# Placement of the three PSUM side-clearing memsets in the prompt block inversion, and the PE waits on them

A Trainium2 kernel in raw Bass, reviewed for correctness before it was run.

## The reference

~~~python
import jax, jax.numpy as jnp
from jax import lax
import numpy as np
D_MODEL = 1024
BATCH = 1
SEQ = 2048
DEPTH = 1
DEC_BATCH = 8
DEC_SEQ = 4
PAST_LEN = 16384
PAGE_SIZE = 128
MIX_W = D_MODEL
H_GLA = 4
DV_GLA = MIX_W // 2 // H_GLA
DK_GLA = DV_GLA // 2
GLA_RANK = 16
GLA_TAU = 16.0
H_GDN = 4
DK_GDN = MIX_W // 2 // H_GDN
DV_GDN = DK_GDN
GDN_CONV_W = 4
D_FF = ((8 * D_MODEL // 3) + 127) // 128 * 128
FFN_CONV_W = 3
CHUNK = 32
EPS = 1e-6
GLA_QK = H_GLA * DK_GLA
GLA_V = H_GLA * DV_GLA
GDN_QK = H_GDN * DK_GDN
GDN_V = H_GDN * DV_GDN
GDN_CONV_C = 2 * GDN_QK + GDN_V
IN_SIZES = [GLA_QK, GLA_QK, GLA_V, GLA_V, GLA_RANK, GDN_CONV_C, GDN_V, H_GDN, H_GDN]
N_IN = sum(IN_SIZES)
IN_IDX = list(np.cumsum(IN_SIZES)[:-1].tolist())
kernel_name = "hymba_gla_gdn_convffn_step"
def rmsnorm(x, g):
    xf = x.astype(jnp.float32)
    y = xf * lax.rsqrt(jnp.mean(xf * xf, axis=-1, keepdims=True) + EPS) * g.astype(jnp.float32)
    return y.astype(x.dtype)
def l2norm(x):
    xf = x.astype(jnp.float32)
    return xf * lax.rsqrt(jnp.sum(xf * xf, axis=-1, keepdims=True) + EPS)
def causal_dwconv(x, buf, w):
    W = w.shape[0]
    C = x.shape[-1]
    xc = jnp.concatenate([buf.astype(x.dtype), x], axis=1)
    y = lax.conv_general_dilated(xc, w[:, None, :].astype(x.dtype), (1,), 'VALID',
                                 dimension_numbers=('NWC', 'WIO', 'NWC'),
                                 feature_group_count=C)
    return y, xc[:, xc.shape[1] - (W - 1):]
def to_chunks(a):
    B, T = a.shape[0], a.shape[1]
    pad = (-T) % CHUNK
    a = jnp.pad(a, [(0, 0), (0, pad)] + [(0, 0)] * (a.ndim - 2))
    nc = (T + pad) // CHUNK
    a = a.reshape((B, nc, CHUNK) + a.shape[2:])
    perm = (1, 0, 3, 2) + tuple(range(4, a.ndim))
    return a.transpose(perm)
def from_chunks(o, T):
    nc, B, H, C, dv = o.shape
    return o.transpose(1, 0, 3, 2, 4).reshape(B, nc * C, H, dv)[:, :T]
def gla_chunked(q, k, v, log_a, h0):
    T = q.shape[1]
    f32 = jnp.float32
    qc, kc, vc, ac = (to_chunks(t.astype(f32)) for t in (q, k, v, log_a))
    incl = jnp.tril(jnp.ones((CHUNK, CHUNK), bool))
    def step(h, inp):
        qi, ki, vi, ai = inp
        b = jnp.cumsum(ai, axis=-2)
        diff = b[..., :, None, :] - b[..., None, :, :]
        decay = jnp.exp(jnp.where(incl[:, :, None], diff, -jnp.inf))
        attn = jnp.einsum('bhid,bhjd,bhijd->bhij', qi, ki, decay)
        o = (jnp.einsum('bhij,bhjv->bhiv', attn, vi)
             + jnp.einsum('bhid,bhdv->bhiv', qi * jnp.exp(b), h))
        b_last = b[..., -1:, :]
        h_new = (jnp.exp(b_last)[..., 0, :, None] * h
                 + jnp.einsum('bhjd,bhjv->bhdv', ki * jnp.exp(b_last - b), vi))
        return h_new, o
    h_fin, o = lax.scan(step, h0.astype(f32), (qc, kc, vc, ac))
    return from_chunks(o, T), h_fin
def gdn_chunked(q, k, v, g, beta, h0):
    T = q.shape[1]
    f32 = jnp.float32
    qc, kc, vc, gc, bc = (to_chunks(t.astype(f32)) for t in (q, k, v, g, beta))
    incl = jnp.tril(jnp.ones((CHUNK, CHUNK), bool))
    strict = jnp.tril(jnp.ones((CHUNK, CHUNK), bool), -1)
    eye = jnp.eye(CHUNK, dtype=f32)
    def step(h, inp):
        qi, ki, vi, gi, bi = inp
        G = jnp.cumsum(gi, axis=-1)
        diff = G[..., :, None] - G[..., None, :]
        decay = jnp.exp(jnp.where(incl, diff, -jnp.inf))
        kk = jnp.einsum('bhid,bhjd->bhij', ki, ki)
        L = jnp.where(strict, bi[..., :, None] * kk * decay, 0.0)
        eG = jnp.exp(G)[..., None]
        rhs = bi[..., None] * (vi - eG * jnp.einsum('bhid,bhdv->bhiv', ki, h))
        U = lax.linalg.triangular_solve(L + eye, rhs, left_side=True, lower=True,
                                        unit_diagonal=True)
        qk = jnp.einsum('bhid,bhjd->bhij', qi, ki) * decay
        o = eG * jnp.einsum('bhid,bhdv->bhiv', qi, h) + jnp.einsum('bhij,bhjv->bhiv', qk, U)
        G_last = G[..., -1:]
        h_new = (jnp.exp(G_last)[..., None] * h
                 + jnp.einsum('bhjd,bhjv->bhdv', ki * jnp.exp(G_last - G)[..., None], U))
        return h_new, o
    h_fin, o = lax.scan(step, h0.astype(f32), (qc, kc, vc, gc, bc))
    return from_chunks(o, T), h_fin
def trunk(x, st_gla, st_gdn, st_conv, st_ffn, params):
    (norm1_g, w_in, gla_w_a2, gla_b_a, gla_norm_g, gdn_conv_w, gdn_a_log, gdn_dt_bias,
     gdn_norm_g, w_out, norm2_g, w_up, ffn_conv_w, w_down, norm_f_g) = params
    B, T = x.shape[0], x.shape[1]
    dt = x.dtype
    n_gla, n_gdn, n_conv, n_ffn = [], [], [], []
    for l in range(DEPTH):
        hn = rmsnorm(x, norm1_g[l])
        proj = hn @ w_in[l]
        q_a, k_a, v_a, gate_a, low_a, qkv_b, z_b, beta_b, dec_b = jnp.split(proj, IN_IDX, axis=-1)
        q = q_a.reshape(B, T, H_GLA, DK_GLA) * (DK_GLA ** -0.5)
        k = k_a.reshape(B, T, H_GLA, DK_GLA)
        v = v_a.reshape(B, T, H_GLA, DV_GLA)
        log_a = jax.nn.log_sigmoid((low_a @ gla_w_a2[l] + gla_b_a[l]).astype(jnp.float32)) / GLA_TAU
        o_a, h_a = gla_chunked(q, k, v, log_a.reshape(B, T, H_GLA, DK_GLA), st_gla[l])
        o_a = rmsnorm(o_a.astype(dt), gla_norm_g[l]) * jax.nn.silu(gate_a.reshape(B, T, H_GLA, DV_GLA))
        qkv, conv_new = causal_dwconv(qkv_b, st_conv[l], gdn_conv_w[l])
        qkv = jax.nn.silu(qkv)
        qd, kd, vd = jnp.split(qkv, [GDN_QK, 2 * GDN_QK], axis=-1)
        qd = l2norm(qd.reshape(B, T, H_GDN, DK_GDN)) * (DK_GDN ** -0.5)
        kd = l2norm(kd.reshape(B, T, H_GDN, DK_GDN))
        vd = vd.reshape(B, T, H_GDN, DV_GDN)
        g = -jnp.exp(gdn_a_log[l].astype(jnp.float32)) * jax.nn.softplus(
            dec_b.astype(jnp.float32) + gdn_dt_bias[l].astype(jnp.float32))
        beta = jax.nn.sigmoid(beta_b.astype(jnp.float32))
        o_b, h_b = gdn_chunked(qd, kd, vd, g, beta, st_gdn[l])
        o_b = rmsnorm(o_b.astype(dt), gdn_norm_g[l]) * jax.nn.silu(z_b.reshape(B, T, H_GDN, DV_GDN))
        mix = jnp.concatenate([o_a.reshape(B, T, GLA_V), o_b.reshape(B, T, GDN_V)], axis=-1)
        x = x + mix @ w_out[l]
        hn2 = rmsnorm(x, norm2_g[l])
        up, ffn_new = causal_dwconv(hn2 @ w_up[l], st_ffn[l], ffn_conv_w[l])
        a_f, b_f = jnp.split(up, [D_FF], axis=-1)
        x = x + (jax.nn.silu(a_f) * b_f) @ w_down[l]
        n_gla.append(h_a.astype(st_gla.dtype))
        n_gdn.append(h_b.astype(st_gdn.dtype))
        n_conv.append(conv_new.astype(st_conv.dtype))
        n_ffn.append(ffn_new.astype(st_ffn.dtype))
    y = rmsnorm(x, norm_f_g)
    return y, jnp.stack(n_gla), jnp.stack(n_gdn), jnp.stack(n_conv), jnp.stack(n_ffn)
def setup_inputs(seed: int = 0) -> dict:
    key = jax.random.key(seed)
    ks = jax.random.split(key, 24)
    nrm = jax.random.normal
    f32 = jnp.float32
    dt_min, dt_max = 0.001, 0.1
    dt0 = jnp.exp(jax.random.uniform(ks[13], (DEPTH, H_GDN), f32) * (np.log(dt_max) - np.log(dt_min)) + np.log(dt_min))
    return {
        "x_prompt": nrm(ks[0], (BATCH, SEQ, D_MODEL), f32),
        "x_sample": nrm(ks[1], (DEC_BATCH, DEC_SEQ, D_MODEL), f32),
        "state_gla": 0.3 * nrm(ks[2], (DEPTH, DEC_BATCH, H_GLA, DK_GLA, DV_GLA), f32),
        "state_gdn": 0.1 * nrm(ks[3], (DEPTH, DEC_BATCH, H_GDN, DK_GDN, DV_GDN), f32),
        "state_gdn_conv": nrm(ks[4], (DEPTH, DEC_BATCH, GDN_CONV_W - 1, GDN_CONV_C), f32),
        "state_ffn_conv": nrm(ks[5], (DEPTH, DEC_BATCH, FFN_CONV_W - 1, 2 * D_FF), f32),
        "norm1_g": 1.0 + 0.02 * nrm(ks[6], (DEPTH, D_MODEL), f32),
        "w_in": nrm(ks[7], (DEPTH, D_MODEL, N_IN), f32) * D_MODEL ** -0.5,
        "gla_w_a2": nrm(ks[8], (DEPTH, GLA_RANK, GLA_QK), f32) * GLA_RANK ** -0.5,
        "gla_b_a": 0.1 * nrm(ks[9], (DEPTH, GLA_QK), f32),
        "gla_norm_g": 1.0 + 0.02 * nrm(ks[10], (DEPTH, DV_GLA), f32),
        "gdn_conv_w": nrm(ks[11], (DEPTH, GDN_CONV_W, GDN_CONV_C), f32) * GDN_CONV_W ** -0.5,
        "gdn_a_log": jnp.log(jax.random.uniform(ks[12], (DEPTH, H_GDN), f32, 1.0, 16.0)),
        "gdn_dt_bias": dt0 + jnp.log(-jnp.expm1(-dt0)),
        "gdn_norm_g": 1.0 + 0.02 * nrm(ks[14], (DEPTH, DV_GDN), f32),
        "w_out": nrm(ks[15], (DEPTH, MIX_W, D_MODEL), f32) * MIX_W ** -0.5,
        "norm2_g": 1.0 + 0.02 * nrm(ks[16], (DEPTH, D_MODEL), f32),
        "w_up": nrm(ks[17], (DEPTH, D_MODEL, 2 * D_FF), f32) * D_MODEL ** -0.5,
        "ffn_conv_w": nrm(ks[18], (DEPTH, FFN_CONV_W, 2 * D_FF), f32) * FFN_CONV_W ** -0.5,
        "w_down": nrm(ks[19], (DEPTH, D_FF, D_MODEL), f32) * D_FF ** -0.5,
        "norm_f_g": 1.0 + 0.02 * nrm(ks[20], (D_MODEL,), f32),
    }
def reference(x_prompt, x_sample, state_gla, state_gdn, state_gdn_conv, state_ffn_conv,
              norm1_g, w_in, gla_w_a2, gla_b_a, gla_norm_g, gdn_conv_w, gdn_a_log, gdn_dt_bias,
              gdn_norm_g, w_out, norm2_g, w_up, ffn_conv_w, w_down, norm_f_g):
    params = (norm1_g, w_in, gla_w_a2, gla_b_a, gla_norm_g, gdn_conv_w, gdn_a_log, gdn_dt_bias,
              gdn_norm_g, w_out, norm2_g, w_up, ffn_conv_w, w_down, norm_f_g)
    Bp = x_prompt.shape[0]
    dt = x_prompt.dtype
    z_gla = jnp.zeros((DEPTH, Bp) + state_gla.shape[2:], state_gla.dtype)
    z_gdn = jnp.zeros((DEPTH, Bp) + state_gdn.shape[2:], state_gdn.dtype)
    z_conv = jnp.zeros((DEPTH, Bp) + state_gdn_conv.shape[2:], dt)
    z_ffn = jnp.zeros((DEPTH, Bp) + state_ffn_conv.shape[2:], dt)
    y_prompt, p_gla, p_gdn, p_conv, p_ffn = trunk(x_prompt, z_gla, z_gdn, z_conv, z_ffn, params)
    y_sample, s_gla, s_gdn, s_conv, s_ffn = trunk(x_sample, state_gla, state_gdn, state_gdn_conv,
                                                  state_ffn_conv, params)
    return (y_prompt, y_sample, p_gla, p_gdn, p_conv, p_ffn, s_gla, s_gdn, s_conv, s_ffn)
_drawn_inputs = setup_inputs
def setup_inputs(seed=0):
    import zlib
    import numpy as np
    out = dict(_drawn_inputs(seed))
    spreads = {}
    factors = {'gla_norm_g': 6.229, 'gdn_norm_g': 7.196, 'norm2_g': 2.864, 'norm_f_g': 2.95}
    for name, (base, spread) in spreads.items():
        noise = np.random.default_rng([zlib.crc32(name.encode()), seed]).standard_normal(out[name].shape)
        drawn = base * np.exp(spread * noise) if base else spread * noise
        out[name] = __import__('jax').numpy.asarray(drawn.astype(out[name].dtype))
    for name, factor in factors.items():
        out[name] = (out[name] * factor).astype(out[name].dtype)
    return out
~~~

## The kernel before

This version passed the check below.

Parts that the change does not touch are left out, as marked.

~~~python
import math
from contextlib import ExitStack
from functools import partial
from itertools import product as every
import concourse.bass as bass
from concourse import mybir
F32 = mybir.dt.float32
I32 = mybir.dt.int32
ALU = mybir.AluOpType
ACT = mybir.ActivationFunctionType
AX_X = mybir.AxisListType.X
D = 1024
T = 2048
NB, TS = 8, 4
S = NB * TS
C = 128
TILES = T // C
KT = D // C
H = 4
DKA, DV = 64, 128
RANK = 16
QKV = 3 * H * DV
CT = QKV // C
NIN = 3608
GROUPS = 8
PARTS = 4 * GROUPS
GW = NIN // GROUPS
O_QA, O_VA, O_GA, O_LOW, O_QKV, O_Z, O_BETA, O_DEC = 0, 512, 1024, 1536, 1552, 3088, 3600, 3604
EPS = 1e-6
ABS_BITS = 0x7FFFFFFF
SPANS = [64, 32, 16, 8, 4, 2, 1]
NL = len(SPANS)
SAMPLE_LEVELS = [NL - 2, NL - 1]
E_LAST, E_ZERO = NL, NL + 1
LN_AND_EXP = "natural_log_exp_and_others"
NE = NL + 2
ROUND = 3
ROUNDS = (NL + ROUND) // ROUND
DFF = 2816
FT = DFF // C
ALL = T + S
UB = 5
UW = ALL // UB
YT = TILES + 1
A_MQ_GLA, A_MV_GLA, A_TAPS, A_WU, A_X = 9216, 10240, 10752, 11588, 14080
B11, B21, B22, T1, T2, T3, T4 = range(7)
X_PARTS = ((0, 0, B11), (1, 0, B21), (0, 1, T3), (1, 1, B22))
# ... lines 48 to 55 left out
def mixers(nc, arena, s_states_out, x_prompt, x_sample, x_t, state_gla, state_gdn, state_conv, norm1_g, w_in, w_a2, b_a,
           gla_g, conv_w, a_log, dt_bias, gdn_g, w_out, norm2_g, resid, hn_t,
           gla_p, gdn_p, conv_p, conv_s, w_up, ffn_taps):
    with ExitStack() as ctx:
        def sb(name, shape, dt=F32):
            return ctx.enter_context(nc.sbuf_tensor(name, shape, dt))
        bank = [ctx.enter_context(nc.psum_tensor(f"mixer_bank{i}", [C, 512], F32)) for i in range(8)]
# ... lines 63 to 162 left out
        def sem(name):
            taken.append(ctx.enter_context(nc.semaphore(name)))
# ... lines 165 to 293 left out
        s_held = sem("held")
        s_sides_cleared = sem("sides_cleared")
        s_mv_made = sem("mv_made")
        s_mq_made = sem("mq_made")
# ... lines 298 to 487 left out
        def _(gp):
# ... lines 489 to 529 left out
            def mixer(t, n, sample, out):
                N = S if sample else C
# ... lines 532 to 584 left out
        def _(pe):
# ... lines 586 to 664 left out
            def mixer(t, n, sample, fill, turn_y, following):
                N = S if sample else C
# ... lines 667 to 721 left out
                            x = pe.matmul(out, ke[r, l, g, keys], qe[r, l, g, queries], start=True, stop=True)
                    if a % ROUND == ROUND - 1 or l == NL:
                        x.then_inc(s_at_done, 1)
                fill(9 if sample else 16, 18)
                pe.wait_ge(s_conv_sq, n)
                for p in range(2):
                    if sample:
                        for h in range(H):
                            x = pe.matmul(heads(3 + p)[:, h, 0:N], ones[:, :], th_s[:, 4 * p + h, :],
                                          start=True, stop=True)
                    else:
                        x = pe.matmul(bank[3 + p][:, :], ones[:, :],
                                      th[:, 4 * p:4 * p + 4, :].rearrange("p h i -> p (h i)"),
                                      start=True, stop=True)
                x.then_inc(s_sums_done, 1)
                fill(18, 20)
                pe.wait_ge(s_gcol_out, n)
                for g in range(2):
                    x = pe.transpose(bank[6][0:N, 256 + g * C:256 + (g + 1) * C], kl[:, g, 0:N], ident[:, :])
                x.then_inc(s_kl_turned, 1)
                pe.wait_ge(s_norm_ln, n)
                for h in range(H):
                    x = pe.transpose(heads(4)[0:N, h, :], cv[:, 8 + h, 0:N], ident[:, :])
                x.then_inc(s_v_turned, 1)
                def gla_out():
                    pe.wait_ge(s_va_copied, n)
                    pe.wait_ge(s_at_level, (NL + 1) * t + len(levels) + 1)
                    pe.wait_ge(s_ked_out, n)
                    pe.wait_ge(s_sg_new, t)
                    for h in range(H):
                        pe.matmul(heads(6)[0:N, h, :], at[0:N, h % 2, h // 2, 0:N], va[0:N, h, :],
                                  start=True, stop=False)
                        x = pe.matmul(heads(6)[0:N, h, :], q0[:, h // 2, 0:N], hgla[:, h, :],
                                      start=False, stop=True)
                    x.then_inc(s_og_done, 1)
                def sample_gla_out(part):
                    if part == 0:
                        pe.wait_ge(s_ked_out, n)
                        pe.wait_ge(s_gla_loaded, 16 * H)
                        pe.wait_ge(s_masked_qk, 1)
                    for b in range(2 * part, 2 * part + 2):
                        for h in range(H):
                            pe.matmul(strip(6, h), mq_gla[:, h, b, :], hs_gla[:, h // 2, b, :],
                                      start=(b == 0), stop=False)
                    if part == 3:
                        pe.wait_ge(s_va_copied, n)
                        pe.wait_ge(s_at_level, (NL + 1) * t + len(levels) + 1)
                        for h in range(H):
                            x = pe.matmul(strip(6, h), at[0:S, h % 2, h // 2, 0:S], va[0:S, h, :],
                                          start=False, stop=True)
                        x.then_inc(s_og_done, 1)
                fill(20, 21)
                if not sample:
                    gla_out()
                pe.wait_ge(s_qk_normed, n)
                for h in range(H):
                    x = pe.transpose(heads(3)[0:N, h, :], cv[:, 4 + h, 0:N], ident[:, :])
                x.then_inc(s_k_turned, 1)
                for h in range(H):
                    x = pe.matmul(heads(5)[0:N, h, 0:N], cv[:, 4 + h, 0:N], cv[:, 4 + h, 0:N],
                                  start=True, stop=True)
                x.then_inc(s_kk_done, 1)
                for h in range(H):
                    x = pe.matmul(heads(7)[0:N, h, 0:N], cv[:, 4 + h, 0:N], cv[:, h, 0:N],
                                  start=True, stop=True)
                x.then_inc(s_qk_done, 1)
                fill(21, 22)
                if sample:
                    turn_y()
                if not sample:
                    pe.wait_ge(s_ab_made, n)
                    for h in range(H):
                        x = pe.matmul(heads(7)[:, h, :], ked[:, h // 2 * C:h // 2 * C + C], va[:, h, :],
                                      start=True, stop=True)
                    x.then_inc(s_sg_done, 1)
                pe.wait_ge(s_kb_made, n)
                pe.wait_ge(s_vb_made, n)
                def turn_mixed(g):
                    pe.wait_ge(s_o_gated, 2 * t + g + 1)
                    if not sample and g == 0:
                        pe.wait_ge(s_sg_new, n)
                    for h in range(H):
                        x = pe.transpose(heads(7 - 2 * g)[:, h, 0:N], osq[g][0:N, h, :], ident[0:N, 0:N])
                    x.then_inc(s_mix_turned, 1)
                def block_products(a, l, out, left, right, r, N):
                    if N < C or not 0 < a < NL - 1:
                        return pe.matmul(packed(out[:, 0:N // 2], l), left[:, 0:N], blocks(right[:, 0:N], l, r),
                                         start=True, stop=True)
                    width = max(S, 2 * SPANS[l])
                    for b in range(0, N, width):
                        k = slice(b, b + width)
                        x = pe.matmul(packed(out[k, b // 2:(b + width) // 2], l), left[:, k], blocks(right[:, k], l, r),
                                      start=True, stop=True)
                    return x
                for a, l in enumerate(reversed(levels)):
                    new = pp[a % 2]
                    if a == 5:
                        turn_mixed(0)
                    if a == 1 and not sample:
                        pe.wait_ge(s_sides_cleared, 2 * n)
                    pe.wait_ge(s_ltm_made, NL * t + a + 1)
                    pe.wait_ge(s_xi_new, (NL - 1) * t + a)
                    for h in range(H):
                        if a:
                            x = block_products(a, l, heads(5)[0:N, h], ltm[0:N, h], xi[0:N, h], 0, N)
                        else:
                            x = pe.transpose(heads(5)[0:N, h, 0:N], ltm[0:N, h, 0:N], ident[0:N, 0:N])
                    x.then_inc(s_p_done, 1)
                    if a == NL - 1:
                        for h in range(H):
                            x = pe.transpose(heads(4)[0:N, h, 0:N], xi[0:N, h, 0:N], ident[0:N, 0:N])
                        x.then_inc(s_xi_turned, 1)
                    if a == 1 and not sample:
                        turn_y()
                    else:
                        fill(22 + 2 * a, 23 + 2 * a)
                    if sample:
                        sample_gla_out(2 * a)
                    last = a == len(levels) - 1
                    pe.wait_ge(s_p_out, NL * t + a + 1)
                    turned_later = a == NL - 2
                    if not turned_later:
                        pe.wait_ge(s_pp_cleared, (NL - 1) * t + a + (a < NL - 1))
                    pe.wait_ge(s_xit_new, NL * t + a)
                    if 0 < a and not last:
                        for h in range(H):
                            x = block_products(a, l, heads(3)[0:N, h], xit[0:N, h], new[0:N, h], 0, N)
                    if turned_later:
                        x.then_inc(s_dx_done, 1)
                        fill(23 + 2 * a, 24 + 2 * a)
                        continue
                    for h in range(H):
                        if a:
                            x = block_products(a, l, heads(4)[0:N, h], new[0:N, h], xit[0:N, h], 1, N)
                        else:
                            x = pe.transpose(heads(4)[0:N, h, 0:N], new[0:N, h, 0:N], ident[0:N, 0:N])
                    x.then_inc(s_dx_done, 1)
                    fill(22 + 2 * a if a == 1 and not sample else 23 + 2 * a, 24 + 2 * a)
                    if sample:
                        sample_gla_out(2 * a + 1)
                inv_done = NL * t + len(levels)
                pe.wait_ge(s_xit_new, inv_done)
                for h in range(H):
                    x = pe.matmul(heads(5)[:, h, 0:N], kb[0:N, h, :], xit[0:N, h, 0:N], start=True, stop=True)
                x.then_inc(s_wt_done, 1)
                fill(36, 37)
                pe.wait_ge(s_wt_out, n)
                pe.wait_ge(s_egrow_made, n)
                pe.wait_ge(s_dmin_made, n)
                if sample:
                    pe.wait_ge(s_masked_w, 1)
                else:
                    pe.wait_ge(s_sd_new, t)
                for h in range(H):
                    if sample:
                        pe.matmul(strip(2, h), xit[0:N, h, 0:N], vb[0:N, h, :], start=True, stop=False)
                    else:
                        pe.matmul(heads(2)[0:N, h, :], xit[0:N, h, 0:N], vb[0:N, h, :], start=True, stop=False)
                        x = pe.matmul(heads(2)[0:N, h, :], wt[:, h, 0:N], hgdn[:, h, :],
                                      start=False, stop=True)
                if sample:
                    pe.wait_ge(s_st_loaded, 16 * H)
                    for b, h in every(range(NB), range(H)):
                        x = pe.matmul(strip(2, h), mw_gdn[:, h, b, :], hs_gdn[:, h, b, :],
                                      start=False, stop=(b == NB - 1))
                x.then_inc(s_u_done, 1)
                fill(37, 38)
                def add_gla(first, last):
                    for pos in range(first, last):
                        g, q = divmod(pos, 2)
                        if pos >= 2:
                            pe.wait_ge(s_sg_new, TILES + pos - 1)
                        for e in range(2):
                            h = 2 * g + e
                            part = (mv_gla[3 + q] if h == 3 else mv_gla[h][:, 4 * q:4 * q + 4, :])
                            x = pe.matmul(bank[(4, 1)[pos % 2]][64 * e:64 * e + 64, :],
                                          ked[0:S, g * C + 64 * e:g * C + 64 * e + 64], part, start=True, stop=True)
                        x.then_inc(s_sg_done, 1)
                if sample:
                    pe.wait_ge(s_mv_made, 1)
                    pe.wait_ge(s_hs_made, TILES)
                    add_gla(0, 2)
                    pe.wait_ge(s_mq_made, 1)
                    for b, h in every(range(NB), range(H)):
                        pe.matmul(strip(3, h), mq_gdn[:, h, b, :], hs_gdn[:, h, b, :], start=(b == 0), stop=False)
                pe.wait_ge(s_xi_new, (NL - 1) * t + len(levels) - 1)
                pe.wait_ge(s_u_out, n)
                pe.wait_ge(s_ab_made, n)
                pe.wait_ge(s_qg_made, n)
                if not sample:
                    for h in range(H):
                        x = pe.matmul(heads(4)[:, h, :], kh[:, h, :], uu[:, h, :], start=True, stop=True)
                    x.then_inc(s_sd_done, 1)
                for h in range(H):
                    if sample:
                        x = pe.matmul(strip(3, h), ab[0:N, h, 0:N], uu[0:N, h, :], start=False, stop=True)
                        continue
                    pe.matmul(heads(3)[0:N, h, :], cv[:, h, 0:N], hgdn[:, h, :], start=True, stop=False)
                    x = pe.matmul(heads(3)[0:N, h, :], ab[0:N, h, 0:N], uu[0:N, h, :], start=False, stop=True)
                x.then_inc(s_od_done, 1)
                fill(38, 40)
                if not sample:
                    following()
                    turn_mixed(1)
                    return
                turn_mixed(0)
                add_gla(2, 4)
                def add_gdn(q):
                    for b, h in every(range(4), range(H)):
                        r = slice(S * h, S * h + S)
                        x = pe.matmul(heads((2, 4, 6, 7)[h])[:, b, :], mk_gdn[r, 4 * q + b, :], uu_s[r, :],
                                      start=True, stop=True)
                    x.then_inc(s_sd_done, 1)
                pe.wait_ge(s_masked_k, 1)
                pe.wait_ge(s_us_out, 1)
                pe.wait_ge(s_mix_out, 2 * t + 1)
                pe.wait_ge(s_sg_new, TILES + 3)
                add_gdn(0)
                pe.wait_ge(s_hs_made, TILES)
                project_sample_out(0, 8)
                turn_mixed(1)
                pe.wait_ge(s_mix_out, 2 * n)
                project_sample_out(8, 16)
                pe.wait_ge(s_sd_new, TILES + H)
                add_gdn(1)
            pe.wait_ge(s_ident_made, 2)
            pe.wait_ge(s_at_cleared, 1)
# ... lines 949 to 991 left out
        def _(act):
# ... lines 993 to 1026 left out
            def mixer(t, n, sample, out, fill, front):
                N = S if sample else C
# ... lines 1029 to 1240 left out
        def _(dve):
# ... lines 1242 to 1269 left out
            def mixer(t, n, sample, out, front):
                N = S if sample else C
# ... lines 1272 to 1408 left out
                                                 in1=cv[:, 4 * p:4 * p + 4, 0:N], op0=ALU.add, op1=ALU.mult)
                x.then_inc(s_conv_silu, 1)
                dve.wait_ge(s_egrow_made, n)
                dve.wait_ge(s_lt_made, t)
                dve.wait_ge(s_dti_made, t)
                for h in range(H):
                    x = dve.tensor_scalar(dtt[0:N, h, 0:N], heads(2)[0:N, h, 0:N], gcol[0:N, h:h + 1], 0.0,
                                          ALU.subtract, ALU.min)
                x.then_inc(s_dmin_made, 1)
                dve.wait_ge(s_eg_made, n)
                dve.wait_ge(s_kb_made, t)
                dve.scalar_tensor_tensor(out=begcol[0:N, :], in0=egcol[0:N, :], scalar=-1.0,
                                         in1=nbeta[0:N, :], op0=ALU.mult, op1=ALU.mult)\
                    .then_inc(s_beg_made, 1)
                dve.wait_ge(s_dtt_made, n)
                dve.wait_ge(s_ab_made, t)
                m_ = (incl_s if sample else incl)[0:N, 0:N]
                dve.tensor_tensor(dti[0:N, :, 0:N], dtt[0:N, :, 0:N],
                                  m_.unsqueeze(1).to_broadcast([N, H, N]), ALU.mult)\
                    .then_inc(s_dti_made, 1)
                if sample:
                    dve.memset(at[0:S, :, :, 0:S], 0.0).then_inc(s_at_cleared, 1)
                    dve.wait_ge(s_at_cleared, 2)
                if sample:
                    turn_levels(0, len(levels))
                    evacuate_out(t, 0, C)
                    evacuate_out(t, 1, C)
                turn_levels(len(levels) if sample else 6, NL + 1)
                dve.wait_ge(s_norm_rs, n)
                for p in range(2):
                    x = dve.tensor_tensor(cv[:, 4 * p:4 * p + 4, 0:N], cv[:, 4 * p:4 * p + 4, 0:N],
                                          tq[:, 4 * p:4 * p + 4, 0:N], ALU.mult)
                x.then_inc(s_qk_normed, 1)
                dve.wait_ge(s_k_turned, n)
                dve.wait_ge(s_beg_made, n)
                dve.wait_ge(s_wt_done, t)
                dve.tensor_tensor(kb[0:N, :, :], heads(3)[0:N, :, :],
                                  begcol[0:N, :].unsqueeze(2).to_broadcast([N, H, DV]), ALU.mult)\
                    .then_inc(s_kb_made, 1)
                if sample:
                    for h in range(H):
                        x = dve.tensor_scalar(kh_s[S * h:S * h + S, :], heads(3)[0:S, h, :], gdec[0:S, h:h + 1], None,
                                              ALU.mult)
                    x.then_inc(s_kh_made, 1)
                else:
                    dve.wait_ge(s_sd_done, t)
                    dve.tensor_tensor(kh[0:N, :, :], heads(3)[0:N, :, :],
                                      gdec[0:N, :].unsqueeze(2).to_broadcast([N, H, DV]), ALU.mult)\
                        .then_inc(s_kh_made, 1)
                dve.wait_ge(s_v_turned, n)
                dve.wait_ge(s_betas_made, n)
                dve.tensor_tensor(vb[0:N, :, :], heads(4)[0:N, :, :],
                                  hbeta[0:N, :].unsqueeze(2).to_broadcast([N, H, DV]), ALU.mult)\
                    .then_inc(s_vb_made, 1)
                dve.wait_ge(s_kk_done, n)
                dve.wait_ge(s_ltm_made, NL * t)
                dve.tensor_tensor(lt[0:N, :, 0:N], heads(5)[0:N, :, 0:N], dtt[0:N, :, 0:N], ALU.mult)\
                    .then_inc(s_lt_made, 1)
                dve.wait_ge(s_qk_done, n)
                dve.wait_ge(s_dti_made, n)
                dve.tensor_tensor(ab[0:N, :, 0:N], heads(7)[0:N, :, 0:N], dti[0:N, :, 0:N], ALU.mult)\
                    .then_inc(s_ab_made, 1)
                dve.wait_ge(s_egrow_made, n)
                dve.tensor_tensor(cv[:, 0:4, 0:N], cv[:, 0:4, 0:N], egrow[:, :, 0:N], ALU.mult)\
                    .then_inc(s_qg_made, 1)
                if sample:
                    dve.wait_ge(s_hs_cleared, 1)
                    for h in range(H):
                        r = slice(64 * (h % 2), 64 * (h % 2) + 64)
                        x = dve.tensor_tensor(mq_gla[r, h, :, :], cols_s[r, :, :],
                                              q0[r, h // 2, 0:S].unsqueeze(1).to_broadcast([64, NB, S]), ALU.mult)
                    x.then_inc(s_masked_qk, 1)
                def keep_gla():
                    dve.wait_ge(s_sg_done, n)
                    for h in range(H):
                        r = slice(64 * (h % 2), 64 * (h % 2) + 64)
                        x = dve.scalar_tensor_tensor(out=hgla[r, h, :], in0=hgla[r, h, :],
                                                     scalar=ex[r, E_ZERO, h // 2, C - 1:C],
                                                     in1=heads(7)[r, h, :], op0=ALU.mult, op1=ALU.add)
                    x.then_inc(s_sg_new, 1)
                def sum_squares():
                    dve.wait_ge(s_o_squared, 2 * t + 1)
                    dve.tensor_reduce(o_ss[0:N, 0, :], osq[0][0:N, :, :], AX_X, ALU.add).then_inc(s_o_summed, 1)
                def gate_out(g):
                    dve.wait_ge(s_o_rsed, 2 * t + g + 1)
                    dve.wait_ge(s_o_summed, 2 * t + g + 1)
                    dve.wait_ge(s_gates_silu, 2 * n)
                    for h in range(H):
                        x = dve.scalar_tensor_tensor(out=osq[g][0:N, h, :],
                                                     in0=strip(6 - 3 * g, h) if sample else heads((6, 3)[g])[0:N, h, :],
                                                     scalar=o_rs[0:N, g, h:h + 1], in1=gate[0:N, g, h, :],
                                                     op0=ALU.mult, op1=ALU.mult)
                    x.then_inc(s_o_gated, 1)
                unit = ident[0:N, 0:N].unsqueeze(1).to_broadcast([N, H, N])
                for a, l in enumerate(reversed(levels)):
                    last = a == len(levels) - 1
                    some = [N, H, N // (2 * SPANS[l]), SPANS[l]]
                    new = pp[a % 2][0:N, :, 0:N]
                    extra = NL - len(levels) if last else 0
                    dve.wait_ge(s_p_done, NL * t + a + 1)
                    dve.wait_ge(s_dx_done, NL * t + a)
                    product = packed(heads(5)[0:N, :, 0:N // 2], l) if a else blocks(heads(5)[0:N, :, 0:N], l, 0)
                    dve.tensor_tensor(blocks(new, l, 0), product,
                                      nbeta[0:N, :].unsqueeze(2).unsqueeze(3).to_broadcast(some), ALU.mult)\
                        .then_inc(s_p_out, 1 + extra)
                    if a == 0 and not sample:
                        dve.memset(heads(3)[:, :, 0:C // 2], 0.0)
                        dve.wait_ge(s_p_out, NL * t + 1)
                        dve.memset(heads(5)[:, :, 0:C // 2], 0.0).then_inc(s_sides_cleared, 1)
                    if a == 0:
                        dve.wait_ge(s_p_out, NL * t + 1)
                        dve.wait_ge(s_pp_cleared, (NL - 1) * t + 1)
                        dve.tensor_tensor(xi[0:N, :, 0:N], unit, new, ALU.add)\
                            .then_inc(s_xi_new, 1)
                        if not sample:
                            keep_gla()
                            sum_squares()
                    if a == 1 and out and not sample:
                        keep_y(t, C)
                    if a == NL - 1:
                        dve.wait_ge(s_xi_turned, t + 1)
                        before = levels[len(levels) - a]
                        dve.tensor_copy(blocks(xit[0:N, :, 0:N], before, 1), blocks(heads(4)[0:N, :, 0:N], before, 1))\
                            .then_inc(s_xit_new, 1)
                    dve.wait_ge(s_dx_done, NL * t + a + 1)
                    if a:
                        dve.wait_ge(s_xi_new, (NL - 1) * t + a)
                        dve.wait_ge(s_xit_new, NL * t + a)
                    if 0 < a and not last:
                        v = blocks(xi[0:N, :, 0:N], l, 0)
                        dve.tensor_tensor(v, v, packed(heads(3)[0:N, :, 0:N // 2], l), ALU.add)\
                            .then_inc(s_xi_new, 1)
                    if a and a != NL - 2:
                        v = blocks(xit[0:N, :, 0:N], l, 1)
                        dve.tensor_tensor(v, v, packed(heads(4)[0:N, :, 0:N // 2], l), ALU.add)\
                            .then_inc(s_xit_new, 1)
                    elif a == 0:
                        dve.tensor_tensor(xit[0:N, :, 0:N], unit, heads(4)[0:N, :, 0:N], ALU.add)\
                            .then_inc(s_xit_new, 1)
                        if not sample:
                            dve.wait_ge(s_xit_new, NL * t + 1)
                            dve.memset(heads(4)[:, :, 0:C // 2], 0.0).then_inc(s_sides_cleared, 1)
                    if a == 3:
                        gate_out(0)
                if sample:
                    dve.wait_ge(s_wt_out, n)
                    for h in range(H):
                        x = dve.tensor_tensor(mw_gdn[:, h, :, :], cols_s[:, :, :],
                                              wt[:, h, 0:S].unsqueeze(1).to_broadcast([C, NB, S]), ALU.mult)
                    x.then_inc(s_masked_w, 1)
                    dve.wait_ge(s_qg_made, n)
                    for h in range(H):
                        x = dve.tensor_tensor(mq_gdn[:, h, :, :], cols_s[:, :, :],
                                              cv[:, h, 0:S].unsqueeze(1).to_broadcast([C, NB, S]), ALU.mult)
                    x.then_inc(s_mq_made, 1)
                    keep_y(t, C)
                    sum_squares()
                    dve.wait_ge(s_og_done, n)
                    for g in range(2):
                        eb = ex[:, E_ZERO, g, 0:S].rearrange("p (b i) -> p b i", b=NB)[:, :, TS - 1:TS]
                        x = dve.tensor_tensor(hs_gla[:, g, :, :], hs_gla[:, g, :, :],
                                              eb.to_broadcast([C, NB, DV]), ALU.mult)
                    x.then_inc(s_sg_scaled, 1)
                    gate_out(0)
                    dve.wait_ge(s_sg_scaled, 1)
                def add_gla(first, last):
                    for pos in range(first, last):
                        g, q = divmod(pos, 2)
                        dve.wait_ge(s_sg_done, TILES + pos + 1)
                        dve.tensor_tensor(hs_gla[:, g, 4 * q:4 * q + 4, :], hs_gla[:, g, 4 * q:4 * q + 4, :],
                                          heads((4, 1)[pos % 2]), ALU.add).then_inc(s_sg_new, 1)
                def scale_gdn(h):
                    eb = egrow[:, h, 0:S].rearrange("p (b i) -> p b i", b=NB)[:, :, TS - 1:TS]
                    dve.tensor_tensor(hs_gdn[:, h, :, :], hs_gdn[:, h, :, :],
                                      eb.to_broadcast([C, NB, DV]), ALU.mult).then_inc(s_sd_scaled, 1)
                def add_gdn(q):
                    dve.wait_ge(s_sd_done, TILES + q + 1)
                    for h in range(H):
                        dve.tensor_tensor(hs_gdn[:, h, 4 * q:4 * q + 4, :], hs_gdn[:, h, 4 * q:4 * q + 4, :],
                                          heads((2, 4, 6, 7)[h]), ALU.add).then_inc(s_sd_new, 1)
                if sample:
                    add_gla(0, 2)
                    dve.wait_ge(s_od_done, n)
                    scale_gdn(0)
                dve.wait_ge(s_o_squared, 2 * n)
                dve.tensor_reduce(o_ss[0:N, 1, :], osq[1][0:N, :, :], AX_X, ALU.add).then_inc(s_o_summed, 1)
                if not sample:
                    dve.wait_ge(s_od_done, n)
                    dve.tensor_tensor(hgdn[:, :, :], hgdn[:, :, :],
                                      egrow[:, :, C - 1:C].to_broadcast([C, H, DV]), ALU.mult)\
                        .then_inc(s_sd_scaled, 1)
                    dve.wait_ge(s_sd_scaled, n)
                    dve.wait_ge(s_sd_done, n)
                    dve.tensor_tensor(hgdn[:, :, :], hgdn[:, :, :], heads(4), ALU.add)\
                        .then_inc(s_sd_new, 1)
                gate_out(1)
                front()
                if sample:
                    add_gla(2, 4)
                    scale_gdn(1)
                    evacuate_out(n, 0, S)
                    evacuate_out(n, 1, S)
                    scale_gdn(2)
                    scale_gdn(3)
                    dve.wait_ge(s_sd_scaled, TILES + H)
                    add_gdn(0)
# ... lines 1615 to 1646 left out
def mlp(nc, arena, s_states_out, w_up, w_down, norm_f_g, resid, hn_t, y_p, y_s, ffn_p, ffn_s,
        gla_s, gdn_s):
    with ExitStack() as ctx:
        def sb(name, shape, dt=F32):
            return ctx.enter_context(nc.sbuf_tensor(name, shape, dt))
        PASSES = ((0, 2, 256, 0, 8), (T // 2, 3, 176, 8, 9))
        J0 = (0, 2 * FT)
        PAIRS = FT // 2
        OUTS = (28, 29)
        CLOSING = (16, 18)
        Q0 = (0, OUTS[0] * (PAIRS - 1) + CLOSING[0])
        ORDER = (0, 1, 4, 5, 2, 6, 3, 7)
        PW = T // 2 + S
        HK = KT // 2
        S1, S2, S3, S4 = range(4)
        bank = [ctx.enter_context(nc.psum_tensor(f"mlp_bank{i}", [C, 512], F32)) for i in range(8)]
# ... lines 1663 to 1689 left out
        def sem(name):
            return ctx.enter_context(nc.semaphore(name))
# ... lines 1692 to 1748 left out
        END_J = 5 * FT
        END_Q = Q0[1] + OUTS[1] * (PAIRS - 1) + CLOSING[1]
# ... lines 1751 to 1858 left out
        def _(pe):
            def product(out, left, slot, ps, g, first):
                N = PASSES[ps][2]
# ... lines 1862 to 1866 left out
            def m1(ps, f, p, g):
                J = group(ps, f, g)
# ... lines 1869 to 1873 left out
            def up(ps, f, p, fill):
                G = PASSES[ps][1]
# ... lines 1876 to 1878 left out
                for g in range(G):
                    J = group(ps, f, g)
# ... lines 1881 to 1990 left out
        def _(act):
            def m1_out(ps, f, p, g):
                N = PASSES[ps][2]
                c0 = 2 + 2 * N * g
                J = group(ps, f, g)
# ... lines 1996 to 2000 left out
            def first_taps(ps, f, p, g):
                _, G, N, _, _ = PASSES[ps]
                J = group(ps, f, g)
# ... lines 2004 to 2022 left out
            def tanh(ps, f, g):
                n = 2 * PASSES[ps][2]
                J = group(ps, f, g)
# ... lines 2026 to 2029 left out
            def up(ps, f, p):
                _, G, N, _, _ = PASSES[ps]
                for g in range(G):
                    J = group(ps, f, g)
# ... lines 2034 to 2050 left out
            for ps in range(2):
# ... lines 2052 to 2060 left out
                for k, t in enumerate(ORDER + (8,) * ps):
                    N = S if t == 8 else C
# ... lines 2063 to 2089 left out
        def _(gp):
            def x_sums(ps):
                _, G, N, _, _ = PASSES[ps]
# ... lines 2093 to 2118 left out
            def taps(ps, f, p):
# ... lines 2120 to 2122 left out
                F = FT * ps + f
# ... lines 2124 to 2133 left out
            def keep(ps, f, p):
                G = PASSES[ps][1]
                J = group(ps, f, G)
# ... lines 2137 to 2200 left out
        def _(dve):
            def add(ps, f, p, g, between=(), behind=()):
                N = PASSES[ps][2]
                J = group(ps, f, g)
# ... lines 2205 to 2247 left out
            def conv(ps, f, p, g, a, i):
                _, G, N, _, _ = PASSES[ps]
                J = group(ps, f, g)
# ... lines 2251 to 2286 left out
            def up(ps, i, p, e, parts=()):
                f = 2 * i + e if isinstance(i, int) else dve.snap(2 * i + e)
                G = PASSES[ps][1]
# ... lines 2290 to 2317 left out
            def finish(ps, k, t):
                N = S if t == 8 else C
                K = 8 * ps + k
# ... lines 2321 to 2330 left out
            def close(ps):
                n, o = first_out(ps, PAIRS - 1), 0
                order = ORDER + (8,) * ps
                for k, t in enumerate(order):
                    N = S if t == 8 else C
# ... lines 2336 to 2387 left out
def hybrid_layer(nc, x_prompt, x_sample, x_t, state_gla, state_gdn, state_gdn_conv,
# ... lines 2389 to 2391 left out
    resid = nc.dram_tensor("resid", (T + S, D), F32, kind="Internal").ap()
    hn_t = nc.dram_tensor("hn_t", (D, T + S), F32, kind="Internal").ap()
    xp, xs = x_prompt[0], x_sample.rearrange("b t d -> (b t) d")
    with nc.sbuf_tensor("arena", [C, KT * NIN], F32) as arena, nc.semaphore("states_out") as s_states_out:
# ... lines 2396 to 2410 left out
_INS = ["x_prompt", "x_sample", "x_t", "state_gla", "state_gdn", "state_gdn_conv",
        "norm1_g", "w_in", "gla_w_a2", "gla_b_a", "gla_norm_g", "gdn_conv_w", "gdn_a_log",
        "gdn_dt_bias", "gdn_norm_g", "w_out", "norm2_g", "w_up", "ffn_taps", "w_down", "norm_f_g"]
_OUTS = [(1, T, D), (NB, TS, D), (1, 1, H, DKA, DV), (1, 1, H, DV, DV), (1, 1, 3, QKV),
         (1, 1, 2, 2 * DFF), (1, NB, H, DKA, DV), (1, NB, H, DV, DV), (1, NB, 3, QKV),
         (1, NB, 2, 2 * DFF)]
def kernel(**inputs):
# ... lines 2418 to 2426 left out
    for name in _INS:
        a = _np.ascontiguousarray(laid[name])
        arrays[f"in_{name}_dram"] = a
        args.append(nc.dram_tensor(f"in_{name}_dram", a.shape, _mybir.dt.from_np(a.dtype),
                                   kind="ExternalInput").ap())
    for i, shape in enumerate(_OUTS):
        args.append(nc.dram_tensor(f"out_{i}_dram", shape, F32, kind="ExternalOutput").ap())
# ... lines 2434 to 2437 left out
~~~

## The change

Each prompt tile inverts its triangular factor level by level, and the left halves of banks 3, 4 and 5 must be zeroed before the block products write parts of them. The change takes the bank 3 memset off the critical path by issuing it on the vector engine before the wait for the first PE transpose. It also splits the PE wait at level 1. The bank 5 product now needs only the first clear, and the wait for the bank 4 clear moves to just before the bank 4 product.

~~~diff
--- before.py
+++ after.py
@@ -817,9 +817,9 @@
                     new = pp[a % 2]
                     if a == 5:
                         turn_mixed(0)
                     if a == 1 and not sample:
-                        pe.wait_ge(s_sides_cleared, 2 * n)
+                        pe.wait_ge(s_sides_cleared, 2 * t + 1)
                     pe.wait_ge(s_ltm_made, NL * t + a + 1)
                     pe.wait_ge(s_xi_new, (NL - 1) * t + a)
                     for h in range(H):
                         if a:
@@ -845,8 +845,10 @@
                     pe.wait_ge(s_xit_new, NL * t + a)
                     if 0 < a and not last:
                         for h in range(H):
                             x = block_products(a, l, heads(3)[0:N, h], xit[0:N, h], new[0:N, h], 0, N)
+                    if a == 1 and not sample:
+                        pe.wait_ge(s_sides_cleared, 2 * n)
                     if turned_later:
                         x.then_inc(s_dx_done, 1)
                         fill(23 + 2 * a, 24 + 2 * a)
                         continue
@@ -1504,16 +1506,17 @@
                     last = a == len(levels) - 1
                     some = [N, H, N // (2 * SPANS[l]), SPANS[l]]
                     new = pp[a % 2][0:N, :, 0:N]
                     extra = NL - len(levels) if last else 0
+                    if a == 0 and not sample:
+                        dve.memset(heads(3)[:, :, 0:C // 2], 0.0)
                     dve.wait_ge(s_p_done, NL * t + a + 1)
                     dve.wait_ge(s_dx_done, NL * t + a)
                     product = packed(heads(5)[0:N, :, 0:N // 2], l) if a else blocks(heads(5)[0:N, :, 0:N], l, 0)
                     dve.tensor_tensor(blocks(new, l, 0), product,
                                       nbeta[0:N, :].unsqueeze(2).unsqueeze(3).to_broadcast(some), ALU.mult)\
                         .then_inc(s_p_out, 1 + extra)
                     if a == 0 and not sample:
-                        dve.memset(heads(3)[:, :, 0:C // 2], 0.0)
                         dve.wait_ge(s_p_out, NL * t + 1)
                         dve.memset(heads(5)[:, :, 0:C // 2], 0.0).then_inc(s_sides_cleared, 1)
                     if a == 0:
                         dve.wait_ge(s_p_out, NL * t + 1)
~~~

## The check

The check is the build for the chip, then a run in the instruction-level simulator with its race detector on. The run must end, and the outputs must be finite and agree with the reference within bounds. The ways it can end:

A. it passes
B. a data race: two accesses to the same memory (SBUF, PSUM or DRAM) that nothing orders, a PSUM bank conflict among them
C. a semaphore race: a wait that different increments can meet, or an increment or clear that is not ordered with a wait and can change what the wait sees
D. deadlock or hang: instructions wait on each other for ever, whether the build finds the cycle, the simulator stops, or the run times out
E. NaN or inf turns up in an output or on the way
F. wrong values: finite, but they differ from the reference by more than the check allows
G. a read of memory that was never written or still holds another tile's data, or an access out of bounds
H. the build refuses the kernel: no space, an operand or instruction that the hardware rules do not allow, or a check of the builder such as low-precision accumulation
I. the chip stops the program with an error

## The review, before the run

**Count of `s_sides_cleared`.** There are two increments per prompt tile, both from the vector engine in program order. The `heads(5)` memset brings it to 2t+1 and the `heads(4)` memset to 2t+2 = 2n. PE waits for 2t+1 before the level 1 product into bank 5, and for 2n before the level 1 product into bank 4. No other increment is visible, and sample trips use neither side. This is safe.

**Bank 5.** The a=0 `tensor_tensor` reads it, then `dve.wait_ge(s_p_out, NL * t + 1)`, then the memset and increment, then PE at 2t+1. This is safe.

**Bank 4.** `xit` is made, then `dve.wait_ge(s_xit_new, NL * t + 1)`, then the memset and increment. PE's new wait for 2n stands ahead of the `heads(4)` products. At a=1 the `turned_later` branch (a=5) is not taken. This is safe.

**Bank 3 towards PE.** The `heads(3)` memset precedes the `heads(5)` memset in the vector queue. Reaching 2t+1 therefore covers both clears before PE's level 1 `heads(3)` product. This is safe.

**Deadlock.** The level 1 product needs 2t+1, `s_ltm_made` and `s_xi_new`. The wait for 2n needs the vector engine's a=0 tail, which waits on the a=0 `s_dx_done`. PE issues that before a=1, so there is no cycle. `turn_y()` may now start before the bank 4 clear. The sample path calls it while banks 3 to 7 are live, so it very likely uses another bank.

**Bank 3 towards earlier accesses.** This is the place that deserves the least trust. Bank 3 holds the transposed k. PE writes it and signals `s_k_turned`, which the vector engine awaits. The vector engine then reads it twice: `kb` with `heads(3)[0:N, :, :]` and `begcol`, and `kh` with `heads(3)[0:N, :, :]` and `gdec`. The memset overwrites columns 0 to 63 of each head, which both of them read.

Before the change, the memset followed `dve.wait_ge(s_p_done, NL * t + a + 1)`. PE reaches that increment only after `pe.wait_ge(s_kb_made, n)` and `pe.wait_ge(s_vb_made, n)`. `vb` is queued behind `kh`, so the wait proved both reads finished.

After the change, the vector waits between `kh` and the memset are these:
- `s_v_turned`, `s_kk_done` and `s_qk_done` come from PE, which needs at most `s_qk_normed` for them, earlier than `kb`.
- `s_betas_made` supplies `hbeta`; nothing visible ties it to this trip's `kh`.
- `s_ltm_made` at NL*t belongs to the previous trip.
- `s_dti_made` comes from an instruction before `kb`.
- `s_egrow_made` at n was already awaited before `kb`.

None of them shows that `kb` or `kh` has completed. Nothing on the vector engine waits for `s_kh_made` at n or `s_kb_made` at n. The write-after-read on bank 3 rests on queue order alone.

The kernel does not otherwise trust queue order for such a pair. It waits on its own `s_p_out` before clearing bank 5 and on its own `s_xit_new` before clearing bank 4. It also waits on `s_kb_made` at t before rewriting `begcol`. The Trainium skill (VectorE: DVE Perf Modes) says the drain between vector instructions is no data-visibility fence, though its measurements are of read-after-write. A detector that orders accesses by semaphores should report the memset against `kh` on the first prompt tile. A `dve.wait_ge(s_kh_made, n)` before the memset would close it.

**Values.** With in-order execution the zeros land after the reads, and every product still finds cleared sides. Shapes and dtypes are unchanged. If the detector accepts queue order for a same-engine write after read, the version passes.

**Other engines on bank 3.** The scalar engine presumably reads the norm sums there before `s_qk_normed`, hence before the k transposes. A hidden later read is a small risk.

Chances: A 0.30, B 0.62, C 0.02, D 0.02, E 0.005, F 0.02, G 0.005, H 0.005, I 0.005.

Forecast: B.

## The result

The version failed with a data race.

~~~text
RaceCondition: Single-core race (core 0)
WRITE(mixer_bank3) without proper synchronization with prior op READ(mixer_bank3) which is DVE instruction #136, but this WRITE is only synchronized with DVE instructions through #134.
Prior Instruction I-11840 : DVE TensorTensor wait:S[sd_done]>=0 out=[dt.float32@th_set+512:[[1536, 128], [1, 512]]] in=[dt.float32@mixer_bank3_set:[[512, 128], [1, 512]], dt.float32@gdec_set:[[4, 128], [1, 4], [0, 128]]] op=AluOpType.mult  update:S[kh_made]++1
Current Instruction I-11852 : DVE Memset out=[dt.float32@mixer_bank3_set:[[512, 128], [128, 4], [1, 64]]] mode=Const constant=0 
~~~

## The repair

A later version passed the same check. Against the failing version:

~~~diff
--- before.py
+++ after.py
@@ -1502,18 +1502,19 @@
                                                      op0=ALU.mult, op1=ALU.mult)
                     x.then_inc(s_o_gated, 1)
                 unit = ident[0:N, 0:N].unsqueeze(1).to_broadcast([N, H, N])
                 for a, l in enumerate(reversed(levels)):
                     last = a == len(levels) - 1
                     some = [N, H, N // (2 * SPANS[l]), SPANS[l]]
                     new = pp[a % 2][0:N, :, 0:N]
                     extra = NL - len(levels) if last else 0
                     if a == 0 and not sample:
+                        dve.wait_ge(s_kh_made, n)
                         dve.memset(heads(3)[:, :, 0:C // 2], 0.0)
                     dve.wait_ge(s_p_done, NL * t + a + 1)
                     dve.wait_ge(s_dx_done, NL * t + a)
                     product = packed(heads(5)[0:N, :, 0:N // 2], l) if a else blocks(heads(5)[0:N, :, 0:N], l, 0)
                     dve.tensor_tensor(blocks(new, l, 0), product,
                                       nbeta[0:N, :].unsqueeze(2).unsqueeze(3).to_broadcast(some), ALU.mult)\
                         .then_inc(s_p_out, 1 + extra)
                     if a == 0 and not sample:
                         dve.wait_ge(s_p_out, NL * t + 1)
~~~

## Why

**The fault.** For a prompt tile the vector engine reads bank 3 twice after the k transposes. It forms `kb` from `heads(3)[0:N, :, :]` and `begcol`, then `kh` from `heads(3)[0:N, :, :]` and `gdec`. The moved line `dve.memset(heads(3)[:, :, 0:C // 2], 0.0)` writes columns 0 to 63 of each head of that bank. In the failing version no semaphore wait between the `kh` read and this write shows that the read has completed.

**Why the old place was ordered.** The memset used to stand behind `dve.wait_ge(s_p_done, NL * t + a + 1)`. PE gives that increment at a=0 only after `pe.wait_ge(s_kb_made, n)` and `pe.wait_ge(s_vb_made, n)`. On the vector engine `vb` is queued behind `kh`. So the chain `kh`, `vb`, `s_vb_made`, PE, `s_p_done`, memset ordered the write after the read. The bank 3 clear had no wait of its own and depended on one placed there for bank 5. Moving it above that wait cut the chain.

**The waits that remain.** Those between `kh` and the moved memset are on `s_v_turned`, `s_betas_made`, `s_kk_done`, `s_ltm_made` at NL*t, `s_qk_done`, `s_dti_made` and `s_egrow_made`. The PE ones need no more than `s_qk_normed` from the vector engine, which comes before `kb`. Of the others, `s_ltm_made` at NL*t belongs to the previous trip, and `s_dti_made` and `s_egrow_made` come from before `kb`; what raises `s_betas_made` is not printed.

**The message.** The prior instruction reads `mixer_bank3_set` and `gdec_set` and updates `S[kh_made]`, so it is `kh`. Its `wait:S[sd_done]>=0` is `dve.wait_ge(s_sd_done, t)` with t=0, so this is the first prompt tile. The current instruction is a memset with the pattern 4 heads by 64 columns on bank 3, which is the moved line. The write is ordered only through vector instruction #134, and `kh` is #136. That fits #134 as the last product before `s_qk_normed` and #135 as `kb`, so that neither read is covered. The tool does not print what #134 and #135 are, so this is an inference.

**The repair.** The one added line, `dve.wait_ge(s_kh_made, n)`, makes the memset wait for this trip's `kh`. `s_kh_made` rises once per prompt tile, so n at trip t means the current one. The message speaks of order "through" an instruction number, and `kb` stands ahead of `kh` in the same queue, so the one wait covers both reads. The passing run agrees with this. The line supplies the missing order; it does not merely hide the pair from the check. No cycle can arise, because the increment is already ahead of the wait in the same queue.

**Unrelated lines.** The split PE waits, `2 * t + 1` before the bank 5 product and `2 * n` before the bank 4 product, are unchanged in the version that passed. So is the earlier place of the memset itself. The split PE waits have nothing to do with the failure, and the earlier place is sound in this check once the memset has its own wait.

**Not settled.** The check stopped at this race, so whether the failing version's values would have been right is not run. What the move gains in time is not shown either.

## On a chip

Harm on a chip is unlikely but not shown to be impossible: the vector queue is strict FIFO, and by the code `vb`, `lt`, `ab` and the scaling of `cv` stand between the `kh` read and the memset. The Trainium skill (VectorE: DVE Perf Modes) measured stale data only for back-to-back read-after-write, and one intervening vector instruction removed it. No write-after-read of this kind is measured there, and the failing version was not run on a chip.

## The review in hindsight

The review was right in letter, line, instruction pair and tile. The deciding step was to ask what the old place of the memset had supplied: "`vb` is queued behind `kh`, so the wait proved both reads finished", traced from `s_p_done` through PE's waits on `s_kb_made` and `s_vb_made`. It then listed every remaining vector wait and found that none reached `kb` or `kh`.

The second useful step was to read the kernel's own habit. The bank 5 clear waits on the vector engine's own `s_p_out` before overwriting what that engine has just read. That is the same write-after-read on one engine, so it showed that queue order was not relied on there. The review also named the wait that the repair added.

No real flaw shows. The 0.30 left on A rested on the chance that the detector accepts queue order for such a pair, which the precedent in the code already spoke against.

## What to carry to other kernels

When an instruction is moved ahead of a wait, list every earlier access to its memory that the wait had covered, including those covered only through another engine's waits. Accesses by the same engine count too: this check did not accept queue order between a vector read of a PSUM bank and a later vector write to it. If the old order came through a wait meant for another buffer, give the moved instruction its own order after each access on that list, on whichever engines they run.
